# A change to a kernel

A Trainium2 kernel in Tile. Each change is traced through the code before it is run; then its result is given, and at the end why.

## The inputs

From the reference program:

~~~python
D_MODEL = 1024
BATCH = 1
SEQ = 2048
DEPTH = 1
CHUNK = 64
NORM_EPS = 1e-6
ATT_HEADS = 8
ATT_HEAD_DIM = 64
ATT_WIDTH = ATT_HEADS * ATT_HEAD_DIM
LEFT_CHUNKS = 8
BAND_CHUNKS = LEFT_CHUNKS + 1
MAX_REL_DIST = 256
N_REL = 2 * MAX_REL_DIST + 1
MLSTM_HEADS = 4
MLSTM_HEAD_DIM = 128
MLSTM_WIDTH = MLSTM_HEADS * MLSTM_HEAD_DIM
CONV_WIDTH = 4
D_FF = 4 * D_MODEL
IN_SIZES = (ATT_WIDTH, ATT_WIDTH, ATT_WIDTH,
            MLSTM_WIDTH, MLSTM_WIDTH, MLSTM_WIDTH, MLSTM_WIDTH,
            MLSTM_HEADS, MLSTM_HEADS,
            D_MODEL, D_MODEL)
D_IN = 3 * ATT_WIDTH + 4 * MLSTM_WIDTH + 2 * MLSTM_HEADS + 2 * D_MODEL
kernel_name = "hybrid_gated_chunkattn_mlstm_block"
_drawn_inputs = setup_inputs
def setup_inputs(seed: int = 0) -> dict:
    key = jax.random.key(seed)
    ks = jax.random.split(key, 16)
    f32 = jnp.float32
    nrm = lambda k, shape, scale: jax.random.normal(k, shape, f32) * scale
    return {
        "x": nrm(ks[0], (BATCH, SEQ, D_MODEL), 1.0),
        "mix_norm_g": 1.0 + nrm(ks[1], (DEPTH, D_MODEL), 0.02),
        "w_in": nrm(ks[2], (DEPTH, D_MODEL, D_IN), D_MODEL ** -0.5),
        "conv_w": nrm(ks[3], (DEPTH, CONV_WIDTH, 2 * MLSTM_WIDTH), CONV_WIDTH ** -0.5),
        "conv_b": nrm(ks[4], (DEPTH, 2 * MLSTM_WIDTH), 0.01),
        "b_igate": nrm(ks[5], (DEPTH, MLSTM_HEADS), 0.1),
        "b_fgate": 3.0 + 3.0 * jax.random.uniform(ks[6], (DEPTH, MLSTM_HEADS), f32),
        "rel_bias": nrm(ks[7], (DEPTH, ATT_HEADS, N_REL), 0.2),
        "mh_norm_g": 1.0 + nrm(ks[8], (DEPTH, MLSTM_WIDTH), 0.02),
        "w_att_proj": nrm(ks[9], (DEPTH, ATT_WIDTH, D_MODEL), ATT_WIDTH ** -0.5),
        "w_mlstm_proj": nrm(ks[10], (DEPTH, MLSTM_WIDTH, D_MODEL), MLSTM_WIDTH ** -0.5),
        "w_out": nrm(ks[11], (DEPTH, D_MODEL, D_MODEL), D_MODEL ** -0.5),
        "ffn_norm_g": 1.0 + nrm(ks[12], (DEPTH, D_MODEL), 0.02),
        "w_up": nrm(ks[13], (DEPTH, D_MODEL, D_FF), D_MODEL ** -0.5),
        "w_down": nrm(ks[14], (DEPTH, D_FF, D_MODEL), D_FF ** -0.5),
        "final_norm_g": 1.0 + nrm(ks[15], (D_MODEL,), 0.02),
    }
def setup_inputs(seed=0):
    import zlib
    import numpy as np
    out = dict(_drawn_inputs(seed))
    spreads = {}
    factors = {'mix_norm_g': 4.739,
     'conv_b': 64.0,
     'b_igate': 200.0,
     'rel_bias': 6.763,
     'mh_norm_g': 78.421,
     'ffn_norm_g': 11.096,
     'final_norm_g': 22.894}
    for name, (base, spread) in spreads.items():
        noise = np.random.default_rng([zlib.crc32(name.encode()), seed]).standard_normal(out[name].shape)
        drawn = base * np.exp(spread * noise) if base else spread * noise
        out[name] = __import__('jax').numpy.asarray(drawn.astype(out[name].dtype))
    for name, factor in factors.items():
        out[name] = (out[name] * factor).astype(out[name].dtype)
    return out
~~~

## The kernel

This version passes the check below. Parts that the changes do not touch are left out, as marked.

~~~python
import collections
import concourse.bass as bass
import concourse.tile as tile
# ... lines 4 to 10 stand in the diff
D = 1024
S = 2048
T = 512
NB = S // T
NT = T // P
KT = D // P
AH, AD = 8, 64
MH = 4
FF = 4096
EPS = 1e-6
MID = (EPS * 1024 / 128) ** 0.5
NEG = -1e30
# ... lines 23 to 45 left out
class Event:
    def __init__(self):
        self.at = None
class Pool:
    def __init__(self, items):
        self.free = [((0.0, "sp"), n, i) for n, i in enumerate(items)]
        self.n = len(items)
# ... lines 53 to 64 left out
class Flow:
# ... lines 66 to 68 left out
    LAT = dict(pe=dict(act=190.0, dve=190.0, pool=190.0),
               act=dict(pe=220.0, act=130.0, dve=130.0, pool=180.0),
               dve=dict(pe=220.0, act=130.0, dve=130.0, pool=155.0), pool=dict(pe=290.0, act=130.0, dve=60.0),
               sp=dict())
# ... lines 73 to 78 left out
    def spawn(self, gen, prio=2):
        th = Thread(gen, prio, self.count, self.now)
        self.count += 1
        self._step(th, None)
    def set(self, ev):
        ev.at = self.now
    def put(self, pool, *items, late=0.0):
        for i in items:
            pool.free.append(((self.now[0] + late, self.now[1]), pool.n, i))
            pool.n += 1
            if isinstance(pool, Banks):
                pool.dense.discard(id(i))
# ... lines 91 to 176 left out
def act_ns(n, ps=False, ap=0):
    return (51 if ps else 93) + 0.834 * n + 93 * ap
def dve_ns(n):
    return 70 + 1.042 * n
# ... lines 181 to 184 left out
class Layer:
    LATE = 4000.0
    def __init__(self, tc, pool, psum, io):
        self.tc, self.nc, self.io = tc, tc.nc, io
        self.fl = Flow()
        self.make_tiles(pool, psum)
    def make_tiles(self, pool, psum):
# ... lines 192 to 194 left out
        self.wsplit = Pool([f32r(f"wsp{i}", 2, 1024) for i in range(3)])
        self.wraw = Pool([f32(f"wraw{i}", 1024) for i in range(4)])
# ... lines 197 to 212 stand in the diff
        self.ghead = f32("ghead", MH)
# ... lines 214 to 221 stand in the diff
                   ("lf", "a", "e", "d", "s", "s2", "p", "bc", "bl", "u", "um", "ml", "mt")}
        self.gf = [f32(f"g_gf{i}", NT, 8) for i in range(NB - 1)]
        self.rq = f32("r_q", 2, NT)
        self.rows = [None, None]
        self.rin = [f32(f"r_in{b}", NT) for b in range(NB)]
        self.ex = f32("g_ex", 4, 16)
        self.rec_room, self.sum_room = Pool([0] * N_REC), Pool([0])
        self.hs = Pool([f32(f"hs{i}", 8, NT) for i in range(2)])
        self.rr = {n: f32(f"r_{n}", NT) for n in ("z0", "z1")}
    def setup(self):
        nc, io = self.nc, self.io
        nc.vector.memset(self.half, -0.5)
        nc.vector.memset(self.ones, 1.0)
        (bk,) = yield "get", self.banks, 1
        yield "pe", 0
        for _ in range(10):
# ... lines 238 to 245 left out
        yield "sp", 700, 2000
        nc.sync.dma_start(self.const, io["consts"].rearrange("p (a b) -> p a b", a=2))
        self.fl.set(self.ev_const)
    def setup_late(self):
# ... lines 250 to 278 stand in the diff
        for h in range(MH):
            nc.vector.memset(self.cst[h], 0.0)
        for i in range(2):
            nc.vector.memset(self.cum[i], -3e38)
    def weights(self):
        part = lambda q, m: ("part", (q, m))
# ... lines 285 to 287 left out
        yield from (part(Q_IN[IN_FIRST[0]], m) for m in range(7))
# ... lines 289 to 307 left out
    def loader(self):
        fl, io = self.fl, self.io
# ... lines 310 to 337 left out
    def sum_w(self, q, after=()):
        fl, V = self.fl, self.nc.vector
        yield "get", self.sum_room, 1
        for h in range(2):
# ... lines 342 to 345 left out
            kept = [Event() for _ in range(4)]
# ... lines 347 to 349 left out
            for n, dst, x, y in ((0, a, c, a), (2, c, d, c), (1, a, d, a), (3, b, b, a)):
                if n == 1:
                    yield "wait", [kept[0]]
# ... lines 353 to 355 left out
            yield "wait", kept
# ... lines 357 to 363 left out
    def split_w(self, i, src, raw, sent=None):
# ... lines 365 to 373 left out
        self.fl.put(self.wraw, raw, late=self.LATE)
    def split_first(self, src, raw, sent):
        fl, nc = self.fl, self.nc
# ... lines 377 to 379 left out
        for k, ev in enumerate(evs):
# ... lines 381 to 399 left out
        fl, nc = self.fl, self.nc
# ... lines 401 to 408 left out
        fl, V = self.fl, self.nc.vector
# ... lines 410 to 437 left out
        fl.put(self.wraw, d, late=self.LATE)
        yield "wait", [spilt[1]]
        yield from sub(3, a, c, a)
        fl.put(self.wraw, c, late=self.LATE)
        yield from self.split_now(i + 5, b)
        yield "wait", [spilt[2]]
        fl.put(self.wraw, b, late=self.LATE)
        yield from self.split_now(i + 6, a)
        yield "wait", [spilt[3]]
        fl.put(self.wraw, a, late=self.LATE)
# ... lines 448 to 452 left out
    def mm3(self, ps, lh, ll, rh, rl, first, last):
        mm = self.nc.tensor.matmul
        mm(ps, lh, rh, start=first, stop=False)
        mm(ps, lh, rl, start=False, stop=False)
        mm(ps, ll, rh, start=False, stop=last)
    def token_tiles(self, srcs, evs, after, release=False):
        fl = self.fl
# ... lines 460 to 482 left out
        fl = self.fl
# ... lines 484 to 495 left out
    def quad(self, A, aev, after, release):
        fl = self.fl
        bank, clear = {}, {}
        mm = self.nc.tensor.matmul
        for m, z in enumerate(PLACES):
            w = yield from self.next_w()
            wv = w.rearrange("p a (k n c) -> p a k n c", k=4, n=2)
            for n in range(2):
# ... lines 504 to 506 left out
                else:
                    yield "wait", [clear[z, n]]
                ps = bank[z, n]
                for k in range(4):
                    if aev[m][k] is not None:
                        yield "wait", [aev[m][k]]
# ... lines 513 to 521 left out
    def product(self, p, m, A, aev, bank, clear, release):
        fl = self.fl
        mm = self.nc.tensor.matmul
        new = clear is None
        for kk in range(1 if p is None else 2):
# ... lines 527 to 529 left out
            for n in range(2):
                if new and kk == 0:
                    bank += (yield "dense", self.banks, 1)
                elif kk == 0:
                    yield "wait", [clear[n]]
                ps = bank[n]
                for k in range(4 if p is None else 2):
                    g = 2 * kk + k
                    yield "wait", [aev[m][g]]
# ... lines 539 to 545 left out
                    else:
                        a = a[:, :, (2 * p + n) * P:(2 * p + n + 1) * P]
                        for x, y in ((0, 0), (1, 0), (0, 1)):
                            mm(ps, a[:, y], wv[:, x, k], start=start and x == y == 0,
                               stop=stop and y == 1, skip_group_check=True)
            fl.put(self.wsplit, w)
        if release is not None:
            fl.put(release, *A[m])
    def in_far(self, A, aev, ring):
# ... lines 555 to 561 stand in the diff
                got = [[[None, None] for _ in range(2)] for _ in IN_ORDER]
                gev = [[E2() for _ in range(2)] for _ in IN_ORDER]
                room = Pool([0] * (4 + 2 * g))
# ... lines 565 to 570 left out
            for i, name in enumerate(IN_ORDER):
# ... lines 572 to 589 left out
                bank, clear = [], E2()
                yield from self.product(p, batch[0], A, aev, bank, None, release)
                if g == 0:
                    t, tev, other = [None, None], E2(), []
                    for n in range(2):
                        fl.spawn(self.park_first(n, t, tev[n], bank[n], clear[n], o), 1)
                    yield from self.product(p, batch[1], A, aev, other, None, release)
                    for n in range(2):
                        fl.spawn(self.park_u2(i, n, t, tev[n], other[n], kept[i][0][n], o), 1)
                    yield from self.product(p, batch[2], A, aev, bank, clear, release)
# ... lines 600 to 612 stand in the diff
                             self.finish_far(finish, n, "a22", 1, got[i], gev[i], bank[n], clear[n], o, room), 1)
                yield from self.product(p, batch[1], A, aev, bank, clear, release)
# ... lines 615 to 625 stand in the diff
        (t[n],) = yield "get", self.ctx, 1
        yield "act!", act_ns(512, True)
        self.nc.scalar.copy(t[n][:, o:o + 512], ps)
        self.fl.set(clear)
# ... lines 630 to 644 left out
    def unpark(self, g, kept, got, gev, room):
        for i, name in enumerate(IN_ORDER):
            o = off(name)
            for x in range(g)[::-1]:
                for n in range(2):
                    yield "get", room, 1
                    yield "wait", [kept[i][x][n]]
# ... lines 652 to 674 left out
        fl = self.fl
# ... lines 676 to 681 left out
    def reserve(self, room, n, after=None):
        if after is not None:
            yield "wait", [after]
        for _ in range(n):
            self.fl.put(room, *(yield "get", self.rpool, 1))
    def down(self, s, m, ring, A, aev, blocks, room):
        fl = self.fl
        mm = self.nc.tensor.matmul
        bank = {}
        for c in range(4):
# ... lines 692 to 698 left out
            for q in range(2):
                w = yield from self.next_w()
                wv = w.rearrange("p a (k n c) -> p a k n c", k=4, n=2)
                for n in range(2):
# ... lines 703 to 705 left out
                    for k in range(4):
                        yield "wait", [aev[m, c][k]]
# ... lines 708 to 715 left out
    def dense(self):
        fl = self.fl
        self.banks.want = 4
# ... lines 719 to 728 left out
        self.banks.want = 0
# ... lines 730 to 750 left out
        for s in range(NS):
# ... lines 752 to 757 left out
            for i in range(N_F):
# ... lines 759 to 763 left out
                if i == N_F - 2:
                    D = {}, {(m, c): [Event() for _ in range(4)] for m in ORDER for c in range(4)}
# ... lines 766 to 789 left out
        fl = self.fl
# ... lines 791 to 795 left out
    def project(self, b, room):
        fl, B = self.fl, self.blk[b]
        none = [None] * KT
        gates = {}
# ... lines 800 to 802 left out
        for j in range(4):
            att = {}
            fl.set(go[j + 1])
            for x in range(2):
                bks = yield from self.pair_tile(B["mix"][4 * x:4 * x + 4], none, "get")
# ... lines 808 to 815 left out
        fl = self.fl
# ... lines 817 to 829 left out
    def merge(self, b, x, j, bk, gates, att):
        fl, V = self.fl, self.nc.vector
        yield "wait", [gates[x, j][1]]
# ... lines 833 to 847 left out
    def norm_in(self, b):
        fl, nc = self.fl, self.nc
        B = self.blk[b]
        r, ev = self.rin[b], [Event() for _ in range(KT)]
        (slot,) = yield "get", self.sc, 1
        tot = slot[0]
# ... lines 854 to 860 left out
        yield "wait", ev
        (bk,) = yield "get", self.banks, 1
        yield "pe~", 900
        for t in range(NT):
            nc.tensor.matmul(bk[:, 2 * t:2 * t + 2], tot[:, t * P:(t + 1) * P], self.ones,
                             start=True, stop=True)
        fl.put(self.sc, slot)
        yield "dve", 75
# ... lines 869 to 875 stand in the diff
        fl, nc = self.fl, self.nc
        for b in (2, 3):
            r, q = self.rin[b], self.rq
            for t in range(NT):
                for g in range(2):
# ... lines 881 to 884 left out
                    nc.sync.dma_start(x5, self.io["x"][row:row + P, g * T:g * T + T])
                    yield "act", act_ns(T, ap=1)
                    nc.scalar.activation(x5, x5, AF.Square, accum_out=q[:, g, t:t + 1])
                    fl.put(self.temp, x)
            yield "dve", 75
# ... lines 890 to 896 stand in the diff
        fl, nc = self.fl, self.nc
# ... lines 898 to 913 left out
    def square_in(self, b, k, x, tot, ev):
        fl, nc = self.fl, self.nc
# ... lines 916 to 932 left out
        if k > 0:
            yield "wait", [ev[k - 1]]
# ... lines 935 to 938 left out
    def split(self, src, dst, scale=1.0):
# ... lines 940 to 951 left out
        fl, B = self.fl, self.blk[b]
# ... lines 953 to 975 left out
    def head(self, b, h, vs, k, q):
        fl, nc, B = self.fl, self.nc, self.blk[b]
        j, rows = h // 2, slice(h % 2 * 64, h % 2 * 64 + 64)
# ... lines 979 to 1012 left out
        fl, nc = self.fl, self.nc
# ... lines 1014 to 1027 left out
    def unit(self, b, h, u, k, q, bias, done):
        fl, nc, B = self.fl, self.nc, self.blk[b]
# ... lines 1030 to 1039 left out
        for kt in range(min(first.values()), i0 + 6):
            use = [i for i in prob if first[i] <= kt <= i + 4]
# ... lines 1042 to 1059 left out
    def weigh(self, b, h, u, pieces, slots, pev, done):
        fl, nc, B = self.fl, self.nc, self.blk[b]
        i0 = 2 * u
        yield "wait", [B["vp_ev"][h // 2]]
        yield "wait", [pev[0]]
        (bk,) = yield "get", self.banks, 1
# ... lines 1066 to 1068 left out
        for pc, sl, ev in zip(pieces, slots, pev):
            yield "wait", [ev]
# ... lines 1071 to 1083 left out
        (tmp,) = yield "get", self.temp, 1
# ... lines 1085 to 1107 left out
        fl, B = self.fl, self.blk[b]
# ... lines 1109 to 1113 left out
        fl, B = self.fl, self.blk[b]
# ... lines 1115 to 1125 left out
        B = self.blk[b]
# ... lines 1127 to 1129 left out
        B = self.blk[b]
        B["mix"] = yield "get", room, 8
        self.fl.set(B["mix_got"])
    def scores(self, b, i, k, q, bias, sct, ev):
        fl, nc = self.fl, self.nc
# ... lines 1135 to 1140 left out
        bks = yield "get", self.banks, halves
# ... lines 1142 to 1165 left out
    def turn(self, piece, slot, prob, first, ev):
        fl, nc = self.fl, self.nc
        (bk,) = yield "get", self.banks, 1
# ... lines 1169 to 1171 left out
        for kt, use in piece:
            for i in use:
                c = (kt - first[i]) * P
                nc.tensor.transpose(bk[:, o:o + P], prob[i][0][:, c:c + P], self.ident)
                o += P
        yield "act", act_ns(o, True)
        nc.scalar.copy(slot[:, 0, :o], bk[:, :o])
        yield "dve", dve_ns(o)
# ... lines 1180 to 1186 stand in the diff
            yield "wait", [self.blk[0]["gates"]]
        (tmp,) = yield "get", self.temp, 1
        if more:
            (add,) = yield "get", self.temp, 1
            yield "wait", [self.gate_ev]
            yield "sp", 800, 2000
# ... lines 1193 to 1202 stand in the diff
            fl.put(self.temp, add)
        yield "pe~", 436
        for c in range(NT):
            nc.tensor.transpose(bk[:, c * 40:c * 40 + 40], tmp[:40, c * P:(c + 1) * P], self.ident[:40, :40])
        gf = self.gf[b % 3]
        gv = bk[:, :160].rearrange("p (a b) -> p a b", a=NT)
        for n in (0, 32):
            yield "dve", 100
            V.tensor_add(gf, gv[:, :, n:n + 8], gf if n else self.bif)
# ... lines 1212 to 1222 stand in the diff
            for k in range(4):
                yield "pe", 433
                for j in range(2):
                    self.nc.tensor.matmul(bk[:40], self.gw[:, k0 + k], A[m][k][:, j],
                                          start=start and x == k == j == 0,
# ... lines 1228 to 1241 stand in the diff
        v4 = lambda n: sm[n].rearrange("p (a b) -> p a b", a=NT)
        gf = self.gf[b % 3]
        ig, fg = gf[:, :, 0:4], gf[:, :, 4:8]
        yield "dve", 85
        V.scalar_tensor_tensor(v4("a"), fg, -1.0, fg, op0=ALU.mult, op1=ALU.max)
# ... lines 1247 to 1250 left out
        V.tensor_scalar(d, e, 2.0, None, op0=ALU.add)
# ... lines 1252 to 1263 left out
        V.scalar_tensor_tensor(p, p, 1.0, s, op0=ALU.add, op1=ALU.mult)
# ... lines 1265 to 1307 left out
        ex = self.ex
# ... lines 1309 to 1317 left out
        nc.scalar.activation(ex, ex, AF.Exp)
        yield "dve", 85
        V.tensor_scalar(ex[:, 1], ex[:, 1], 0.5, None, op0=ALU.mult)
        yield "dve", 85
        V.tensor_scalar(ex[:, 2], ex[:, 2], C1, None, op0=ALU.mult)
# ... lines 1323 to 1335 stand in the diff
            yield "get", self.rec_room, 1
            (r,) = yield "get", self.rpool, 1
# ... lines 1338 to 1341 left out
    def gates_far(self, b):
        yield "wait", [self.blk[b]["gf"]] + (self.blk[b - 1]["rec_ev"] if b > 0 else [])
        (bk,) = yield "get", self.banks, 1
# ... lines 1345 to 1354 stand in the diff
            nc.sync.dma_start(to[:, :512], self.mfar[b].ap()[x])
            fl.set(B["qk_ev"][x])
        yield "wait", self.mv_ev[b]
        yield "sp", 800, 2000
        nc.sync.dma_start(mvv[:, :, :128], self.mvfar[b].ap()[:, :, h * P:(h + 1) * P].rearrange("t p c -> p t c"))
        fl.set(B["mvh_ev"][h])
    def evac_mv(self, b, t, bk):
        fl = self.fl
# ... lines 1363 to 1365 left out
        self.nc.scalar.mul(x[:, :512], bk, self.rin[b][:, t:t + 1])
        fl.put(self.banks, bk)
        yield from self.store(self.mvfar[b].ap()[t], x[:, :512], self.mv_ev[b][t], self.temp, x)
    def rec_head(self, b, h, r):
        fl, nc, B = self.fl, self.nc, self.blk[b]
# ... lines 1371 to 1393 stand in the diff
        fl.put(self.banks, bk)
        yield "wait", [B["qk_ev"][h]]
        (bk,) = yield "get", self.banks, 1
        yield "pe~", 220 * NT
        for c in range(NT):
            sl = slice(c * P, (c + 1) * P)
# ... lines 1400 to 1403 left out
        yield "wait", [B["mvh_ev"][h]]
        mv = [mv.rearrange("p (c n) -> p c n", c=NT)[:, c] for c in range(NT)]
        (hs,) = yield "get", self.hs, 1
        ndv = nd.rearrange("p (c n) -> p c n", c=NT)
        nev = [Event() for _ in range(NT)]
        for c in range(NT):
# ... lines 1410 to 1422 stand in the diff
        yield "dve", 85
        V.scalar_tensor_tensor(hs[:, 0], den, -1.0, den, op0=ALU.mult, op1=ALU.max)
        yield "dve", 85
        V.tensor_tensor(hs[:, 0], hs[:, 0], exh, op=ALU.max)
# ... lines 1427 to 1443 left out
        yield "wait", [self.m_ev[b, 2 * MH + h]]
        yield "sp", 800, 2000
        nc.sync.dma_start(og[:, :512], self.mfar[b].ap()[2 * MH + h])
        (bk,) = yield "get", self.banks, 1
# ... lines 1448 to 1454 left out
        if self.direct(b, 4 + h):
# ... lines 1456 to 1458 left out
            fl.put(self.ctx, kt)
        else:
            fl.spawn(self.keep_mix(b, 4 + h, self.mixd.ap()[b, 4 + h], kt[:, :512], self.ctx, kt), 1)
        fl.put(self.ctx, *[x for x in B["ctx"][h][3:] if x is not kt])
# ... lines 1463 to 1474 stand in the diff
        nc.scalar.activation(tmp[:, :P], nd[:, :P], AF.Square, accum_out=hs[:, 2, c:c + 1])
        fl.put(self.temp, tmp)
        fl.set(ev)
    def take_x(self, s, k, A, aev, ready, read):
        return self.take_parts(self.x_row(s, ready), 1.0, k, self.splitter(k, A, aev, 1.0), aev, read=read, ahead=True, pool=self.ctx)
# ... lines 1480 to 1495 left out
    def kept_row(self, src, kept, queue, g=None):
        def load(b, j, a):
            yield "wait", [kept[b][j]]
# ... lines 1499 to 1508 left out
        return self.take_parts(load, 0.5, k, self.splitter(k, A, aev, 0.5), aev, ahead=True)
# ... lines 1510 to 1512 left out
    def take_parts(self, load, scale, k, give, evs, read=None, ahead=False, pool=None):
        fl, V = self.fl, self.nc.vector
# ... lines 1515 to 1551 left out
    def take_split(self, src, m, k, A, aev, scale=1.0, pool=None):
        (r,) = yield "get", pool or self.rpool, 1
        A[m][k] = r
        yield from self.split(src, r, scale)
        self.fl.set(aev[m][k])
    def combine(self, finish, o=0):
        fl, nc = self.fl, self.nc
        held = [{}, {}]
        ev = [{n: Event() for n in ("p1", "p5", "u2")} for _ in range(2)]
# ... lines 1561 to 1567 left out
        def summed(n, name, to, ps, clear):
            yield "wait", [ev[n][name]]
# ... lines 1570 to 1580 left out
        def after(m, n, ps):
            clear = None if m in (1, 4, 6) else Event()
# ... lines 1583 to 1598 left out
    def spread(self, tiles, evs, k, to, scale=1.0):
# ... lines 1600 to 1603 left out
        fl, V = self.fl, self.nc.vector
# ... lines 1605 to 1634 left out
        fl, nc = self.fl, self.nc
# ... lines 1636 to 1660 left out
        fl, nc = self.fl, self.nc
# ... lines 1662 to 1673 left out
    def after_in(self, s, name):
        fl, nc = self.fl, self.nc
        def finish(n, which, t, ps):
# ... lines 1677 to 1679 left out
            if name in ("q", "k"):
                to, ev = (self.qfar, self.q_ev) if name == "q" else (self.kfar, self.k_ev)
# ... lines 1682 to 1690 left out
            if name == "mo":
# ... lines 1692 to 1694 left out
                dst, ev = self.mfar[b].ap()[2 * MH + j], self.m_ev[b, 2 * MH + j]
            else:
                x, j = name[:2] == "gm", 4 * hi + 2 * int(name[2]) + n
                dst, ev = self.gd[b].ap()[int(x), j], self.g_ev[int(x), b, j]
# ... lines 1699 to 1701 left out
        fl, nc = self.fl, self.nc
# ... lines 1703 to 1727 left out
    def after_out(self, s, q, U):
        fl, nc = self.fl, self.nc
        V = nc.vector
        where = WHERE
        xt = [{w: None for w in where} for _ in range(2)]
        ev = [{w: Event() for w in where} for _ in range(2)]
# ... lines 1734 to 1748 left out
        def add(n, w, done, ps, clear):
            yield "wait", [ev[n][w]]
# ... lines 1751 to 1763 left out
        def after(m, n, ps):
            clear = None if m in (1, 4, 6) else Event()
# ... lines 1766 to 1770 left out
    def x2_tile(self, s, h, j, x, ht, w, hev, spread):
        fl, nc = self.fl, self.nc
        B = self.blk[2 * s + h]
        x5 = x[:, :512]
        kept = Event()
# ... lines 1776 to 1785 left out
        yield "wait", [kept]
        fl.put(self.ctx, x)
    def store(self, dst, src, ev, pool=None, item=None, queue="sp"):
        yield queue, 800, 2000
        self.nc.sync.dma_start(dst, src)
        self.fl.set(ev)
        if pool is not None:
            self.fl.put(pool, item)
    def norm_mid(self, s, h):
        fl, nc, B = self.fl, self.nc, self.blk[2 * s + h]
        (tot,) = yield "get", self.bias, 1
        summed = [Event() for _ in range(KT)]
        yield "wait", B["x2"]
        for j in range(KT):
# ... lines 1800 to 1808 stand in the diff
        yield from self.store(self.midd.ap()[2 * s + h], tot[:, :512], B["mid"], self.bias, tot)
    def square_kept(self, src, j, x, tot, summed, scale=1.0):
        x5 = x[0][:, :512]
        yield "sp", 800, 2000
# ... lines 1813 to 1821 left out
    def take_u(self, s, ring, A, aev, after=None):
        fl = self.fl
        if after is not None:
            yield "wait", [after]
        for _ in range(N_RING[s]):
# ... lines 1827 to 1834 left out
        yield "wait", aev[ORDER[-1], 3]
# ... lines 1836 to 1842 left out
        fl, nc = self.fl, self.nc
# ... lines 1844 to 1859 left out
    def residual(self, s):
        fl, nc = self.fl, self.nc
        done = []
        for o, h in ((0, 0), (4, 1), (0, 1), (4, 0)):
            yield "wait", [self.blk[2 * s + h]["mid"], self.acc_ev[s][o, h]]
# ... lines 1865 to 1876 left out
        V = self.nc.vector
# ... lines 1878 to 1888 left out
    def add_down(self, s, m, j, ps):
        fl, nc = self.fl, self.nc
        V = nc.vector
# ... lines 1892 to 1897 left out
        else:
            yield "wait", [self.t_ev[s][ORDER[ORDER.index(m) - 1]][j]]
            lo, mid, far = (j, 0), (hi, 0), (hi, 1)
# ... lines 1901 to 1915 left out
    def final(self, s):
        fl, nc = self.fl, self.nc
        E = lambda n: [Event() for _ in range(n)]
# ... lines 1919 to 1945 left out
        fl, nc = self.fl, self.nc
# ... lines 1947 to 1969 left out
    def final_mid(self, b, tot, done):
        yield "wait", [self.blk[b]["mid"]]
# ... lines 1972 to 1974 left out
        self.nc.scalar.activation(tot, tot, AF.Square, scale=MID)
# ... lines 1976 to 1980 left out
    def final_late(self):
        fl = self.fl
        for h in range(2):
            (slot,) = yield "get", self.sc, 1
            tot = slot[0]
            yield "wait", self.fin_ev[h]
            summed, ready, sent = [Event() for _ in range(KT + 1)], Event(), []
            for j in range(KT + 1):
                (x,) = yield "get", self.sc, 1
                of, scale = (self.fin[h].ap()[j], 1.0) if j < KT else (self.midd.ap()[h], MID)
# ... lines 1991 to 1998 left out
        fl, nc = self.fl, self.nc
# ... lines 2000 to 2018 left out
        fl, nc = self.fl, self.nc
        yield "wait", summed[:1] if s > 0 else summed
        (bk,) = yield "get", self.banks, 1
# ... lines 2022 to 2053 left out
        fl, nc = self.fl, self.nc
# ... lines 2055 to 2057 left out
        (bk,) = yield "get", self.banks, 1
# ... lines 2059 to 2086 left out
    def build(self):
        fl, nc = self.fl, self.nc
        E = lambda n: [Event() for _ in range(n)]
# ... lines 2090 to 2094 left out
        far = lambda name, *shape: [f32d(f"{name}{b}", *shape) for b in range(NB)]
        self.mvfar = far("mvfar", NT, P, 512)
        self.qfar, self.kfar = far("qfar", 4, 2, P, T), far("kfar", 4, 2, P, T)
        self.mfar, self.gd = far("mfar", 3 * MH, P, T), far("gate", 2, KT, P, T)
        self.ypd = far("yp", KT, P, T)
# ... lines 2100 to 2106 stand in the diff
        self.wi, self.ev_w0 = 0, Event()
        self.wtile = {}
        self.wev, self.wgot = collections.defaultdict(Event), collections.defaultdict(Event)
        self.td_ev = {q: E(2) for q in SUMS.values()}
        self.t_ev = [[E(4) for _ in range(7)] for _ in range(NS)]
# ... lines 2112 to 2122 left out
        self.blk = []
        for b in range(NB):
# ... lines 2125 to 2131 stand in the diff
        fl.spawn(self.norm_in(1), 0)
        fl.spawn(self.loader(), 0)
# ... lines 2134 to 2137 left out
def _layout(np, p):
# ... lines 2139 to 2144 left out
    tiles += [tok(w_in, i, _X["mv"]) for i in range(4)]
# ... lines 2146 to 2157 left out
    for name in sorted((n for n in Q_IN if Q_IN[n] >= N_Q), key=Q_IN.get):
        c = inputs[name]
        wide = 4 if name[:2] == "ga" else 2
        w = np.concatenate([w_in[:, c:c + 2 * P], np.zeros((D, 2 * P), np.float32),
                            w_in[:, c + wide * P:c + (wide + 2) * P], np.zeros((D, 2 * P), np.float32)], axis=1)
# ... lines 2163 to 2171 stand in the diff
    return dict(
        w=np.stack(tiles),
        wf=np.stack(quads),
        x=x,
# ... lines 2176 to 2182 stand in the diff
        b_i=p["b_igate"], b_f=p["b_fgate"],
        ghead=cols(p["mh_norm_g"][0]),
        rb=np.concatenate([rel[:, 129:513], np.repeat(rel[:, 512:], 384, axis=1)], axis=1),
    )
def kernel(**inputs):
# ... lines 2188 to 2193 left out
    io = {k[3:]: nc.dram_tensor(k, a.shape, mybir.dt.from_np(a.dtype), kind="ExternalInput").ap()
          for k, a in arrays.items()}
    io["out"] = nc.dram_tensor("out_x", (S, D), F32, kind="ExternalOutput").ap()
# ... lines 2197 to 2220 left out
~~~

## The check

Each version is built for the chip and then run in the instruction-level simulator with its race detector on. The run must end, and the outputs must be finite and agree with the reference within bounds. A version can fail by a data race, a semaphore race, a deadlock, NaN or inf, wrong values, a read of memory that it has not written, or a refusal by the build. The simulator fills memory that was never written with NaN and refuses most reads of bytes that still belong to an earlier tile. Tile gives a tile its slot at its first write; tiles of one tag take their slots in the order in which the code first writes them, while other ready work may be reordered; a deadlock over slots is found when the kernel is built. The race detector takes semaphore waits and drains, with what follows from them, as order. Queue order serves between TensorE's matmuls and transposes, except in the row-tile case below; on another engine it does not order a compute instruction's write after an earlier compute instruction's read, whatever the distance. It also counts as data races, when nothing orders them, two engines on one PSUM bank and 32-partition quadrant, reads included; two matmuls from different row tiles of one tiling mode into one bank and quadrant; and two Pool instructions in which different Q7 cores both read or both write the same 16 partitions, the cores being counted from each operand's start partition. A wait on an engine's compute instruction covers its earlier compute instructions. Most reads of SBUF or PSUM bytes last written under another tensor's name are refused, padding included.

## Change 1, to the kernel above

~~~diff
--- before.py
+++ after.py
@@ -4,7 +4,6 @@
 from concourse import mybir
 F32 = mybir.dt.float32
 F32R = mybir.dt.float32r
-BF16 = mybir.dt.bfloat16
 AF = mybir.ActivationFunctionType
 ALU = mybir.AluOpType
 P = 128
@@ -197,16 +196,13 @@
         self.rpool = Pool([f32r(f"r{i}", 2, T) for i in range(28)])
         self.bias = Pool([f32(f"bias{i}", 640) for i in range(2)])
         self.sc = Pool([(f32(f"sc{i}", 640), f32(f"scs{i}", 4)) for i in range(4)])
-        self.temp = Pool([f32(f"tmp{i}", 516) for i in range(6)])
+        self.temp = Pool([f32(f"tmp{i}", 512) for i in range(6)])
         self.ctx = Pool([f32(f"ctx{i}", 516) for i in range(16)])
         self.banks = Banks([psum.tile([P, 512], F32, name=f"bank{i}") for i in range(8)])
         self.const = f32("const", 2, P)
         self.ident, self.tri = self.const[:, 0], self.const[:, 1]
         self.ones = f32("ones", 2)
-        self.identb = pool.tile([P, P], BF16, name="identb")
-        self.maskb = pool.tile([P, 1, P], BF16, name="maskb")
-        self.gw = f32r("gw", KT, 40)
-        self.sel = f32("sel", 8)
+        self.gw = f32r("gw", KT + 4, 40)
         self.bif = f32("bif", NT, 8)
         self.cvw = f32("cvw", 8, 5)
         self.gcol = f32("gcol", 3, KT)
@@ -214,8 +210,7 @@
         self.half = f32("half", 4)
         self.hist = f32("hist", 8, 3)
         self.cst = [f32(f"cst{h}", 129) for h in range(MH)]
-        self.mtt = f32r("mtt", T)
-        self.nsel = f32r("nsel", 8)
+        self.part, self.onesr = f32r("part", T), f32r("onesr", 2)
         self.cum = [pool.tile([16, 192], F32, name=f"cum{i}") for i in range(2)]
         self.ms = f32("ms", NT + 1, MH)
         self.sm = {n: f32(f"g_{n}", 16) for n in
@@ -250,29 +245,25 @@
         nc, io, fl = self.nc, self.io, self.fl
         yield "wait", [self.x_sent[6], self.ev_const]
         (raw,) = yield "get", self.temp, 1
-        gwr = raw[:, :64].rearrange("p (a b) -> p a b", a=KT)
+        gwr = raw[:, :96].rearrange("p (a b) -> p a b", a=KT + 4)
         yield "sp", 60, 2200
         nc.sync.dma_start(raw[:, :64], io["gw"])
         yield "dve", 300
-        zero = raw[:, 64:384]
-        nc.vector.memset(zero, 0.0)
-        nc.vector.tensor_copy(self.gw.rearrange("p a b -> p (a b)"), zero)
+        nc.vector.memset(raw[:, 96:336], 0.0)
+        for a in range(0, KT + 4, 6):
+            nc.vector.tensor_copy(self.gw[:, a:a + 6].rearrange("p a b -> p (a b)"), raw[:, 96:336])
+        nc.vector.tensor_sub(raw[:, 64:96], raw[:, 32:64], raw[:, 0:32])
         nc.vector.tensor_copy(self.gw[:, :, 0:8], gwr)
         nc.vector.tensor_sub(self.gw[:, :, 32:40], gwr, self.gw[:, :, 0:8].bitcast(F32))
-        nc.vector.memset(raw[:, :512], 0.0)
-        nc.vector.tensor_copy(self.mtt, raw[:, :512])
+        nc.vector.tensor_copy(self.onesr, self.ones)
         fl.put(self.temp, raw)
         yield "sp", 300, 2200
-        nc.sync.dma_start(self.sel, io["sel"])
         nc.sync.dma_start(self.bif[:, 0, 0:4], io["b_i"].to_broadcast([P, 4]))
         nc.sync.dma_start(self.bif[:, 0, 4:8], io["b_f"].to_broadcast([P, 4]))
         nc.sync.dma_start(self.cvw, io["cvw"].rearrange("p (a b) -> p a b", a=8))
         nc.sync.dma_start(self.ghead, io["ghead"])
         yield "dve", 1000
         nc.vector.tensor_copy(self.bif[:, 1:, :], self.bif[:, 0:1, :].to_broadcast([P, NT - 1, 8]))
-        nc.vector.tensor_copy(self.identb, self.ident)
-        nc.vector.tensor_scalar(self.maskb[:, 0], self.tri, 1.0, -NEG, op0=ALU.subtract, op1=ALU.mult)
-        nc.vector.tensor_scalar(self.nsel, self.sel, -1.0, None, op0=ALU.mult)
         nc.vector.tensor_scalar(self.ghead, self.ghead, 0.5, None, op0=ALU.mult)
         nc.vector.memset(self.hist, 0.0)
         nc.vector.memset(self.ms, 0.0)
@@ -555,7 +546,6 @@
         fl = self.fl
         E2 = lambda: [Event(), Event()]
         kept = [[E2(), E2()] for _ in IN_ORDER]
-        gclear = Event()
         self.banks.want = 4
         for g, batch in enumerate(BATCHES):
             if g < 2:
@@ -600,13 +590,9 @@
                     for n in range(2):
                         fl.spawn(self.finish_ps(finish, n, bank[n]), 1)
                     if i == 1:
-                        (gbk,) = yield "get", self.banks, 1
-                        yield from self.gate_mm(gbk, A, ((0, 0),), True, False)
-                        fl.spawn(self.gates_kept(gbk, gclear), 1)
-                    if i == 2:
-                        yield "wait", [gclear]
-                        yield from self.gate_mm(gbk, A, ((1, 4),), False, True)
-                        fl.spawn(self.gates(2, gbk), 1)
+                        (bk,) = yield "get", self.banks, 1
+                        yield from self.gate_mm(bk, A, ((0, 0), (1, 4)), True, True)
+                        fl.spawn(self.gates(2, bk), 1)
                     continue
                 for n in range(2):
                     fl.spawn(self.park_v(i, n, got[i], gev[i], bank[n], clear[n], kept[i][1][n], o) if g == 1 else
@@ -615,11 +601,10 @@
                 for n in range(2):
                     fl.spawn(self.finish_far(finish, n, "a12" if g == 1 else "a21", 0, got[i], gev[i], bank[n], None,
                                              o, room), 1)
-                if g == 2 and i == 1:
-                    (one, two) = yield "get", self.banks, 2
-                    yield from self.gate_mm(one, A, ((6, 4),), True, True)
-                    yield from self.gate_mm(two, A, ((5, 0),), True, True)
-                    fl.spawn(self.gates(3, one, two, True), 1)
+                if i == 1:
+                    (bk,) = yield "get", self.banks, 1
+                    yield from self.gate_mm(bk, A, ((2, 0),) if g == 1 else ((6, 8),), True, True)
+                    fl.spawn(self.gates_kept(bk) if g == 1 else self.gates(3, bk, True), 1)
         self.banks.want = 0
         fl.put(self.rpool, *(yield "get", ring, 8))
     def park_first(self, n, t, tev, ps, clear, o):
@@ -869,7 +854,7 @@
         nc.vector.tensor_scalar(r, bk[:, :2 * NT].rearrange("p (t a) -> p t a", a=2)[:, :, 0], 1.0 / D, EPS,
                                 op0=ALU.mult, op1=ALU.add)
         fl.put(self.banks, bk)
-        yield "pool", 960
+        yield "pool", 2400
         nc.gpsimd.tensor_tensor(r, r, self.half, op=ALU.pow)
         fl.set(self.ev_r[b])
     def stats_far(self):
@@ -890,7 +875,7 @@
             nc.vector.tensor_add(r, q[:, 0], q[:, 1])
             yield "dve", 75
             nc.vector.tensor_scalar(r, r, 1.0 / D, EPS, op0=ALU.mult, op1=ALU.add)
-            yield "pool", 960
+            yield "pool", 5000
             nc.gpsimd.tensor_tensor(r, r, self.half, op=ALU.pow)
             fl.set(self.ev_r[b])
     def rows_far(self, s, ready, read):
@@ -1180,7 +1165,7 @@
         nc.vector.tensor_sub(slot[:, 1, :o], bk[:, :o], slot[:, 0, :o].bitcast(F32))
         fl.put(self.banks, bk)
         fl.set(ev)
-    def gates(self, b, bk, less=None, more=False):
+    def gates(self, b, bk, more=False):
         fl, nc, B = self.fl, self.nc, self.blk[b]
         V = nc.vector
         if b == 3:
@@ -1193,10 +1178,6 @@
             nc.sync.dma_start(add[:40, :512], self.gated.ap())
         yield "act", act_ns(512, True)
         nc.scalar.copy(tmp[:40, :512], bk[:40])
-        if less is not None:
-            yield "dve", dve_ns(512)
-            V.tensor_sub(tmp[:40, :512], tmp[:40, :512], less[:40])
-            fl.put(self.banks, less)
         if more:
             yield "dve", dve_ns(512)
             V.tensor_add(tmp[:40, :512], tmp[:40, :512], add[:40, :512])
@@ -1212,11 +1193,11 @@
         fl.put(self.temp, tmp)
         fl.put(self.banks, bk)
         fl.set(B["gf"])
-    def gates_kept(self, bk, clear):
+    def gates_kept(self, bk):
         (tmp,) = yield "get", self.temp, 1
         yield "act", act_ns(512, True)
         self.nc.scalar.copy(tmp[:40, :512], bk[:40])
-        self.fl.set(clear)
+        self.fl.put(self.banks, bk)
         yield from self.store(self.gated.ap(), tmp[:40, :512], self.gate_ev, self.temp, tmp)
     def gate_mm(self, bk, A, use, start, stop):
         for x, (m, k0) in enumerate(use):
@@ -1228,14 +1209,12 @@
                                           stop=stop and x == len(use) - 1 and k == 3 and j == 1, skip_group_check=True)
     def gates_in(self, A, aev):
         fl = self.fl
-        for b, use in ((0, (((0, 0), (1, 4)),)), (1, (((0, 0), (6, 4)), ((5, 0),)))):
-            bks = []
-            for part in use:
-                for m, _ in part:
-                    yield "wait", aev[m]
-                bks += (yield "get", self.banks, 1)
-                yield from self.gate_mm(bks[-1], A, part, True, True)
-            fl.spawn(self.gates(b, *bks), 1)
+        for b, use in ((0, ((0, 0), (1, 4))), (1, ((2, 0), (6, 8)))):
+            for m, _ in use:
+                yield "wait", aev[m]
+            (bk,) = yield "get", self.banks, 1
+            yield from self.gate_mm(bk, A, use, True, True)
+            fl.spawn(self.gates(b, bk), 1)
     def gates_rest(self, b, bk):
         fl, nc, B, sm = self.fl, self.nc, self.blk[b], self.sm
         V = nc.vector
@@ -1323,13 +1302,12 @@
         yield "pe~", 428
         for c in range(NT):
             nc.tensor.transpose(bk[:MH, c * P:(c + 1) * P], sm["mt"][:, c * MH:(c + 1) * MH], self.ident)
+        (tmp,) = yield "get", self.temp, 1
         yield "act", act_ns(512, True)
-        nc.scalar.copy(self.mtt[:MH], bk[:MH])
-        yield "dve", dve_ns(512)
-        yield "dve", 85
-        V.tensor_sub(self.mtt[32:32 + MH], bk[:MH], self.mtt[:MH].bitcast(F32))
+        nc.scalar.copy(tmp[:MH, :512], bk[:MH])
         fl.put(self.banks, bk)
         fl.set(B["gates"])
+        fl.spawn(self.store(self.mtd.ap()[b], tmp[:MH, :512], B["rows"], self.temp, tmp), 1)
     def recurrence(self, b):
         fl, B = self.fl, self.blk[b]
         for h in range(MH):
@@ -1345,10 +1323,17 @@
         yield from self.gates_rest(b, bk)
     def load_rec(self, b, h):
         fl, nc, B = self.fl, self.nc, self.blk[b]
-        q, k, mv = (B["ctx"][h][n] for n in (0, 1, 6))
+        q, k, w, mv = (B["ctx"][h][n] for n in (0, 1, 3, 6))
         mvv = mv.rearrange("p (c n) -> p c n", c=NT)
         yield "pool", 120
         nc.gpsimd.memset(mvv[:, :, 128:129], 1.0)
+        yield "wait", [B["rows"]]
+        yield "sp", 800, 2000
+        nc.sync.dma_start(w[:, :512], self.mtd.ap()[b, h:h + 1].to_broadcast([P, T]))
+        yield "pool", 1000
+        nc.gpsimd.affine_select(out=w[:, :512], in_=w[:, :512], pattern=[[0, NT], [1, P]], compare_op=ALU.is_ge,
+                                fill=-NEG, base=0, channel_multiplier=-1)
+        fl.set(B["row_ev"][h])
         for to, x in ((k, MH + h), (q, h)):
             yield "wait", [self.m_ev[b, x]]
             yield "sp", 800, 2000
@@ -1371,23 +1356,19 @@
         V, mm = nc.vector, nc.tensor.matmul
         q, k, _, w, kt, nd, mv = B["ctx"][h]
         ex, cst = self.ex, self.cst[h]
-        yield "wait", [B["gates"]]
-        (bk,) = yield "get", self.banks, 1
-        yield "pe", 440
-        mm(bk.rearrange("p (c t) -> p c t", c=NT), self.identb, self.maskb.to_broadcast([P, NT, P]), start=True, stop=False)
-        mm(bk, self.nsel[:, h:h + 1].to_broadcast([P, P]), self.mtt, start=False, stop=True)
+        yield "wait", [B["gates"], B["row_ev"][h]]
         for c in range(NT):
             n = c * MH + h
             yield "act", act_ns(128, True, 1)
-            nc.scalar.activation(w[:, c * P:(c + 1) * P], bk[:, c * P:(c + 1) * P], AF.Exp,
+            nc.scalar.activation(w[:, c * P:(c + 1) * P], w[:, c * P:(c + 1) * P], AF.Exp, scale=-1.0,
                                  bias=self.sm["u"][:, n:n + 1])
-        fl.put(self.banks, bk)
         yield "wait", [B["qk_ev"][MH + h]]
         (bk,) = yield "get", self.banks, 1
-        yield "pe~", 107 * NT
-        for c in range(NT):
+        kept = NT - 1 if b == NB - 1 else NT
+        yield "pe~", 107 * kept
+        for c in range(kept):
             nc.tensor.transpose(bk[:, c * P:(c + 1) * P], k[:, c * P:(c + 1) * P], self.ident)
-        for c in range(NT):
+        for c in range(kept):
             n = c * MH + h
             yield "act", act_ns(128, True, 1)
             nc.scalar.mul(kt[:, c * P:(c + 1) * P], bk[:, c * P:(c + 1) * P], ex[:, 2, n:n + 1])
@@ -1410,13 +1391,17 @@
             n = c * MH + h
             sl = slice(c * P, (c + 1) * P)
             (bk,) = yield "get", self.banks, 1
-            yield "pe~", 660
+            old = b > 0 or c > 0
+            yield "pe~", 220 * (1 + old + (c < kept))
             mm(bk[:, 0:129], w[:, sl], mv[c], start=True, stop=True)
-            mm(bk[:, 130:259], kt[:, sl], mv[c], start=True, stop=True)
-            mm(bk[:, 260:389], q[:, sl], cst, start=True, stop=True)
-            fl.spawn(self.rec_out(n, bk, ndv[:, c], hs, c, nev[c]), 1)
-            yield "dve", 265
-            V.scalar_tensor_tensor(cst, cst, ex[:, 3, n:n + 1], bk[:, 130:259], op0=ALU.mult, op1=ALU.add)
+            if c < kept:
+                mm(bk[:, 130:259], kt[:, sl], mv[c], start=True, stop=True)
+            if old:
+                mm(bk[:, 260:389], q[:, sl], cst, start=True, stop=True)
+            fl.spawn(self.rec_out(n, bk, ndv[:, c], hs, c, nev[c], old), 1)
+            if c < kept:
+                yield "dve", 265
+                V.scalar_tensor_tensor(cst, cst, ex[:, 3, n:n + 1], bk[:, 130:259], op0=ALU.mult, op1=ALU.add)
         yield "wait", nev
         den = ndv[:, :, 128]
         exh = ex[:, 0].rearrange("p (c m) -> p c m", c=NT)[:, :, h]
@@ -1463,12 +1448,15 @@
         fl.put(self.rpool, r)
         fl.put(self.rec_room, 0)
         fl.set(B["rec_ev"][h])
-    def rec_out(self, n, bk, nd, hs, c, ev):
+    def rec_out(self, n, bk, nd, hs, c, ev, old):
         fl, nc = self.fl, self.nc
         yield "act", act_ns(129, True, 1)
-        nc.scalar.mul(nd, bk[:, 260:389], self.ex[:, 1, n:n + 1])
-        yield "dve", dve_ns(129)
-        nc.vector.tensor_add(nd, bk[:, 0:129], nd)
+        if old:
+            nc.scalar.mul(nd, bk[:, 260:389], self.ex[:, 1, n:n + 1])
+            yield "dve", dve_ns(129)
+            nc.vector.tensor_add(nd, bk[:, 0:129], nd)
+        else:
+            nc.scalar.copy(nd, bk[:, 0:129])
         fl.put(self.banks, bk)
         (tmp,) = yield "get", self.temp, 1
         yield "act", act_ns(128, False, 1)
@@ -1800,9 +1788,16 @@
             (x,) = yield "get", self.sc, 1
             fl.spawn(self.square_kept(self.x2d[2 * s + h].ap()[j], j, x, tot[:, :512], summed), 3)
         yield "wait", summed
+        yield "act", act_ns(512)
+        nc.scalar.copy(self.part, tot[:, :512])
         (bk,) = yield "get", self.banks, 1
-        yield "pe~", 900
-        nc.tensor.matmul(bk, self.ones[:, 0:1].to_broadcast([P, P]), tot[:, :512], start=True, stop=True)
+        for x in range(2):
+            yield "pe", 227
+            nc.tensor.matmul(bk, self.onesr[:, 0:1].to_broadcast([P, P]), self.part, start=x == 0, stop=x == 1,
+                             skip_group_check=True)
+            if x == 0:
+                yield "dve", dve_ns(512)
+                nc.vector.tensor_sub(self.part, tot[:, :512], self.part.bitcast(F32))
         yield "dve", dve_ns(512)
         nc.vector.tensor_scalar(tot[:, :512], bk, 1.0 / D, EPS, op0=ALU.mult, op1=ALU.add)
         fl.put(self.banks, bk)
@@ -2100,7 +2095,7 @@
         self.mixd = f32d("mix", NB, 8, P, T)
         self.parkd = f32d("park", len(IN_ORDER), 2, 2, P, T)
         self.xud = f32d("xu", 7, 4, P, T)
-        self.gated = f32d("gatepart", 40, T)
+        self.gated, self.mtd = f32d("gatepart", 40, T), f32d("mrow", NB, MH, T)
         self.fin_ev = [E(KT) for _ in range(2)]
         self.fin = [f32d(f"fin{h}", KT, P, T) for h in range(2)]
         self.ud = f32d("u", 4, 7, 4, P, T)
@@ -2125,7 +2120,7 @@
             self.blk.append(dict(
                 xg=[], xg_ev=Event(), xn=E(KT), x2=E(KT), kq_all=Event(), begun=Event(), how={}, mix_got=Event(), head_done=E(AH), gates=Event(), ctx={},
                 qk_ev=E(2 * MH), mix=[None] * 8, mix_ev=E(8), mixed=E(8), mix_left=[4] * 4 + [1] * 4, rec_ev=E(MH),
-                mid=Event(), vo={}, vn={}, vp_ev=E(4), mvh_ev=E(MH), gf=Event(), heads_left=[2] * 4))
+                mid=Event(), vo={}, vn={}, vp_ev=E(4), mvh_ev=E(MH), row_ev=E(MH), rows=Event(), gf=Event(), heads_left=[2] * 4))
         fl.spawn(self.setup(), 0)
         fl.spawn(self.norm_in(0), 0)
         fl.spawn(self.sum_w(SUMS[0, 0], self.w_sent), 1)
@@ -2163,9 +2158,6 @@
         quads.append(quad(w, 0, 0))
     x = p["x"][0]
     eye = np.eye(P, dtype=np.float32)
-    sel = np.zeros((P, 8), np.float32)
-    for j in range(8):
-        sel[j, j] = sel[32 + j, j] = 1.0
     cols = lambda v: v.reshape(-1, P).T
     conv = np.concatenate([p["conv_w"][0], p["conv_b"]], axis=0)
     rel = p["rel_bias"][0]
@@ -2176,7 +2168,6 @@
         xt=x.reshape(NB, T, KT, P).transpose(0, 2, 3, 1),
         gw=w_in[:, _X["i"]:_X["i"] + 8].reshape(KT, P, 8).transpose(1, 0, 2).reshape(P, 64),
         consts=np.concatenate([eye, np.triu(np.ones((P, P), np.float32))], axis=1),
-        sel=sel,
         gcol=np.concatenate([cols(p["mix_norm_g"][0]), cols(p["ffn_norm_g"][0]),
                              cols(p["final_norm_g"])], axis=1),
         cvw=conv.reshape(5, 8, P).transpose(2, 1, 0).reshape(P, 40),
~~~

### Trace

1. Inventory, in diff order.
   - BF16, `identb`, `maskb`, `sel`, `mtt` and `nsel` go. `temp` tiles shrink from 516 to 512 columns. `gw` grows to `KT + 4` = 12 slices. `part` [P,512] and `onesr` [P,2], both f32r, arrive.
   - `setup_late` builds slices 8..11 of `gw` and `onesr`.
   - `in_far` and `gates_in` use other gate products: `((2, 0), (6, 8))`.
   - Pool yields change cost only.
   - `gates` loses `less`; `gates_kept` returns its bank.
   - `gates_rest` stores `mt` rows to the new DRAM `mtd`, event `rows`.
   - `load_rec` broadcasts a row into `w` and masks it on Pool, event `row_ev`.
   - `rec_head` and `rec_out` skip dead products with `kept` and `old`.
   - `norm_mid` sums by two f32r matmuls through `part`.
   - `_layout` drops `sel`.

2. Space. Per partition, `temp` loses 6*16 bytes, `identb` and `maskb` 512, `sel` 32, while `gw` gains 4*40*4 = 640; `part` replaces `mtt` at 2048, and `onesr` is smaller than `nsel`. The total is about level.

3. `gw` setup. Are all 12*40 columns written before `gate_mm`? The loop has a = 0 and a = 6, each `self.gw[:, a:a + 6]` = 240 columns from `raw[:, 96:336]`, memset just before. The DMA fills `raw[:, :64]`; `tensor_sub(raw[:, 64:96], raw[:, 32:64], raw[:, 0:32])` fills the rest of `gwr`, which is 12*8 = 96 wide. The two following lines read only those 96 columns. `raw` now ends at 512 and the highest index is 336. `onesr` copies `ones`, memset in `setup`, whose `ev_const` is awaited here.

4. Narrow temps. Does a printed use exceed 512? `gates`, `gates_kept`, `rec_out` and `evac_mv` stop at 512. The 516-wide views, `mvv` and `ndv` (4*129), come from `B["ctx"]`. Some temp users are in left-out lines, so nothing is concluded there.

5. Gate algebra. Old block 1 was A0·W0 + A6·W4 − A5·W0, which fits A0 = a11, A6 = a22, A5 = a11 − a21. New is A2·W0 + A6·(W4 − W0), right only if A2 = a21 + a22. The definition of A[2] is left out. The names `"p1", "p5", "u2"` in `combine` fit a Winograd scheme whose third product is that sum. Index check: (6, 8) with k = 0..3 reads slices 8..11, which exist.

6. Far gates. Is A[1] ready at `i == 1` of g = 0? The products of i = 0 include batch[2] and wait `aev[m][g]` for g = 0..3. The old code used A[1] even later, at i = 2, so it is not released by then. At g = 1 one bank is taken and `gates_kept` puts it back after its copy; at g = 2 `gates(3, bk, True)` waits `gate_ev`, set by the earlier store. Whether batch 1 holds A[2] rests on the left-out `BATCHES`. The `gclear` wait goes with the bank it guarded.

7. Row path. Who writes `w` before the Exp? `mt` is transposed into `bk[:MH]`, 4*128 columns; ACT copies it to `tmp[:4, :512]`; the store writes `mtd[b]` and then sets `rows`. `load_rec` waits `rows` and broadcasts `mtd[b, h:h+1]` over 128 partitions; the Trainium skill's DMA page lets a source repeat. Order between the DRAM write and read is a semaphore that Tile derives.

8. Mask. `affine_select` has value t − p with pattern `[[0, NT], [1, P]]`; it covers 512 elements and keeps t ≥ p, the triu of `tri`. Elsewhere fill is 1e30. `scale=-1.0` then gives exp(u − m) inside, and exp(−1e30 + u) = 0 outside, finite. The old form gave the same with −m through `nsel`. Operands are SBUF, legal for Pool, all starting at partition 0, so Q7 cores keep their partitions.

9. Can `rows` deadlock? `gates_rest` takes a temp while holding a bank. The printed temp holders end without needing that bank: `gates` holds its own bank, `gates_kept` stores and returns, `rec_out` puts its bank before its temp. `rec_head` already waited on `gates` with the ctx tiles held, and `rows` follows after one store.

10. `kept` for b = 3: 3. Chunks 0..2 of `kt` are transposed, scaled and multiplied; chunk 3 of `kt` is not written and its matmul is skipped by `if c < kept`, the cst update too. No later chunk needs that state. For a middle trip, b = 1, c = 2, all three products run.

11. `old` at b = 0, c = 0: `cst` is zero, so the q product is zero, and `nd` is a copy of `bk[:, 0:129]`. Columns 260:389 are not read.

12. Bank return at that trip. Formerly `rec_out` went through ACT, then a DVE add, and then put the bank. Now it puts the bank after ACT alone, while `rec_head` still has to issue `scalar_tensor_tensor(cst, ..., bk[:, 130:259])` after `yield "dve", 265`. Nothing printed makes the put follow that issue. If DVE's queue is long in the flow model, ACT is short (about 252 ns), and another thread takes the bank and issues its matmul first, then Tile's program order gives the state update foreign data: wrong values. It needs DVE backlog beyond ACT time plus the 220 ns ACT-to-PE latency, and this most recently freed bank to be chosen. It can arise at four trips only (one per head). The picker is left out, so it stays open.

13. `norm_mid`. `part` = rounded tot, matmul with `start`, then `part = tot − part` in place, then a second matmul accumulating. The bank holds one group only, and the first matmul clears it as the Trainium skill's PSUM page asks. The in-place subtract waits for the first matmul's read through Tile's write-after-read tracking. `onesr[:, 0:1].to_broadcast([P, P])` is f32r against an f32r moving operand, so dtypes agree.

14. `part` is single while `bias` allows two `norm_mid` threads. Could the second thread's copy land between the first's matmuls? Both sums would have to finish within a microsecond or two. No line forbids the overlap, so this too is a possible wrong value, not a certain one.

15. Weighing. Every printed new operand has a writer, legal engine and matching shape. Among what remains open are two schedule-dependent value faults (steps 12 and 14) and the meaning of A[2]. None is certain. The riskiest new access is the masked row in `w`; it is closed by `yield "wait", [B["gates"], B["row_ev"][h]]`. The forecast is a pass, with wrong values as the leading alternative.

Verdict before the run: it passes the check (chance of passing: 69 in 100).

### Result

The version passed the check. It also gave the right result on a Trainium2 chip.

## Why change 1 passed

A near version produced NaN or inf:

~~~text
NonfiniteError: dt.float32@ctx4_116_set:[[516, 128], [1, 128]]_acted has 522 nonfinite elements, 3.18603515625%
~~~

From that version to this one:

~~~diff
--- before.py
+++ after.py
@@ -1331,4 +1331,7 @@
         yield "sp", 800, 2000
         nc.sync.dma_start(w[:, :512], self.mtd.ap()[b, h:h + 1].to_broadcast([P, T]))
+        yield "pool", 1000
+        nc.gpsimd.affine_select(out=w[:, :512], in_=w[:, :512], pattern=[[0, NT], [1, P]], compare_op=ALU.is_ge,
+                                fill=-NEG, base=0, channel_multiplier=-1)
         fl.set(B["row_ev"][h])
         for to, x in ((k, MH + h), (q, h)):
@@ -1360,7 +1363,4 @@
             nc.scalar.activation(w[:, c * P:(c + 1) * P], w[:, c * P:(c + 1) * P], AF.Exp, scale=-1.0,
                                  bias=self.sm["u"][:, n:n + 1])
-        yield "pool", 1000
-        nc.gpsimd.affine_select(out=w[:, :512], in_=w[:, :512], pattern=[[0, NT], [1, P]], compare_op=ALU.is_ge,
-                                fill=0.0, base=0, channel_multiplier=-1)
         yield "wait", [B["qk_ev"][MH + h]]
         (bk,) = yield "get", self.banks, 1
~~~

The easiest place to break is the exponential of the chunk weights. `w` holds the broadcast row m_t, and the activation forms exp(u_p − m_t) with `scale=-1.0` and `bias=self.sm["u"][:, n:n + 1]`. For t ≥ p, the row at t should already cover key p. For t < p it need not, so where u_p lies far above m_t the exponent is positive and large.

The change masks first. In `load_rec`, `affine_select` with `fill=-NEG` puts 1e30 wherever t − p is negative, so the activation sees −1e30 + u and gives 0. `row_ev` is set only after that, and `rec_head` waits for `B["row_ev"][h]`.

The near version ran the activation on the unmasked row and used `fill=0.0` afterwards. Its message names a 128 by 128 activation output in `ctx4` with 522 nonfinite elements; 522 of 16384 is the printed 3.186 %. The select would have replaced bad entries at t < p, but the check refuses inf on the way. The message does not give positions, but the diff does: both versions form the same exponent at t ≥ p, and this one passed, so the bad entries lie at t < p. The deciding rule, that no NaN or inf may arise in an activation's output even on the way, comes from the check and the message; the mask order comes from the code.

The trace in hindsight. The forecast was right. Step 8 decided it: fill 1e30 before the Exp gives "0 outside, finite". It did not ask what an unmasked Exp would give, and step 15 credits only the wait, which orders the row but does not bound it. 

Step 5 rested on the left-out definition of A[2], step 6 on `BATCHES`; the correct values settle both for this build. Step 12 (bank returned after ACT at four trips) and step 14 (a single `part` for two `norm_mid` threads) rested on left-out scheduling lines. The passing version has both code shapes; the pass shows that neither gave wrong values in the order built.

To carry over. When a causal mask moves from an additive term to a select around an exponential, check that it acts before the exponential with a fill that the scale turns to a large negative, since masked entries can overflow even if they are zeroed later.
